# A change to a kernel

A Trainium2 kernel in raw Bass. Each change is traced through the code before it is run; then its result is given, and at the end why.

## The inputs

From the reference program:

~~~python
D_MODEL = 2048
BATCH = 1
SEQ = 256
DEPTH = 2
N_A_LAYERS = DEPTH // 2
N_B_LAYERS = DEPTH - N_A_LAYERS
POOL_WINDOWS = (2, 4, 8, 16)
N_POOL_GROUPS = len(POOL_WINDOWS)
POOL_GROUP_DIM = D_MODEL // N_POOL_GROUPS
HEAD_DIM = 128
N_HEADS = D_MODEL // HEAD_DIM
Q_BLOCK = 128
N_GROUPS = 4
EXPERTS_PER_GROUP = 4
N_EXPERTS = N_GROUPS * EXPERTS_PER_GROUP
TOP_K_IN_GROUP = 2
D_FF_EXPERT = D_MODEL // 4
EPS = 1e-6
kernel_name = "hybrid_pool_stickbreak_hmoe"
_drawn_inputs = setup_inputs
def setup_inputs(seed: int = 0) -> dict:
    key = jax.random.key(seed)
    ks = jax.random.split(key, 20)
    f32 = jnp.float32
    D, C, HD, F = D_MODEL, POOL_GROUP_DIM, HEAD_DIM, D_FF_EXPERT
    def nrm(k, shape, fan_in):
        return jax.random.normal(k, shape, f32) * fan_in ** -0.5
    def gain(k, shape):
        return 1.0 + 0.05 * jax.random.normal(k, shape, f32)
    return {
        "x": jax.random.normal(ks[0], (BATCH, SEQ, D), f32),
        "norm_mix": gain(ks[1], (DEPTH, D)),
        "norm_ffn": gain(ks[2], (DEPTH, D)),
        "pool_w": nrm(ks[3], (N_A_LAYERS, N_POOL_GROUPS, C, C), C),
        "pool_scale": gain(ks[4], (N_A_LAYERS, D)),
        "kv_norm": gain(ks[5], (D,)),
        "w_kv": nrm(ks[6], (D, 2 * D), D),
        "k_norm": gain(ks[7], (HD,)),
        "w_q": nrm(ks[8], (N_B_LAYERS, D, D), D),
        "q_norm": gain(ks[9], (N_B_LAYERS, HD)),
        "w_o": nrm(ks[10], (N_B_LAYERS, D, D), D),
        "moe_w_grp": nrm(ks[11], (DEPTH, D, N_GROUPS), D),
        "moe_b_grp": 0.01 * jax.random.normal(ks[12], (DEPTH, N_GROUPS), f32),
        "moe_w_rt": nrm(ks[13], (DEPTH, N_GROUPS, D, EXPERTS_PER_GROUP), D),
        "moe_b_rt": 0.01 * jax.random.normal(ks[14], (DEPTH, N_GROUPS, EXPERTS_PER_GROUP), f32),
        "moe_w_gate": nrm(ks[15], (DEPTH, N_EXPERTS, D, F), D),
        "moe_w_up": nrm(ks[16], (DEPTH, N_EXPERTS, D, F), D),
        "moe_w_down": nrm(ks[17], (DEPTH, N_EXPERTS, F, D), F),
    }
def setup_inputs(seed=0):
    import zlib
    import numpy as np
    out = dict(_drawn_inputs(seed))
    spreads = {}
    factors = {'k_norm': 3.891, 'q_norm': 3.918, 'moe_b_grp': 5.177, 'moe_b_rt': 4.401}
    for name, (base, spread) in spreads.items():
        noise = np.random.default_rng([zlib.crc32(name.encode()), seed]).standard_normal(out[name].shape)
        drawn = base * np.exp(spread * noise) if base else spread * noise
        out[name] = __import__('jax').numpy.asarray(drawn.astype(out[name].dtype))
    for name, factor in factors.items():
        out[name] = (out[name] * factor).astype(out[name].dtype)
    return out
~~~

## The kernel

This version passes the check below. Parts that the changes do not touch are left out, as marked.

~~~python
from contextlib import ExitStack
import numpy as np
import concourse.bass as bass
from concourse import mybir
F32 = mybir.dt.float32
BF16 = mybir.dt.bfloat16
I32 = mybir.dt.int32
ALU = mybir.AluOpType
ACT = mybir.ActivationFunctionType
AX_X = mybir.AxisListType.X
P = 128
SEQ = 256
D = 2048
NT = SEQ // P
KD = D // P
# ... lines 16 to 21 left out
EXP = 16
EPG = EXP // NG
FF = 512
KF = FF // P
CAP = 64
NPAIR = EXP // 2
NBLK = 4
BLK = D // NBLK
SLOTS = 12
PAIR_SLOTS = 2 * SLOTS
EXTRA = 5
WIDE = SLOTS + EXTRA
PEELED = 2
AHEAD = PEELED * PAIR_SLOTS
# ... lines 36 to 42 left out
C_ID, C_TRI, C_IOTA = 0, 128, 256
# ... lines 44 to 47 left out
C_END = C_ADD + ZC
REACH = 16
BAND = P + REACH + P
V_MIX, V_Q, V_KV, V_FFN, V_HEAD, V_END = 0, 16, 32, 48, 80, 82
# ... lines 52 to 71 left out
def build(nc, x, norm_mix, norm_ffn, pool_w, pool_scale, kv_norm, w_kv, k_norm, w_q, q_norm, w_o,
          w_grp, b_grp, w_rt, b_rt, w_gate, w_up, w_down, table, bands, out):
    with ExitStack() as ctx:
        def sb(name, shape, dt=F32):
            return ctx.enter_context(nc.sbuf_tensor(name, shape, dt))
        def sem(name):
            return ctx.enter_context(nc.semaphore(name))
        ring = sb("ring", [P, SLOTS, 2048])
        resid = sb("resid", [P, NT, D])
        const = sb("const", [P, C_END])
# ... lines 82 to 90 left out
        slot_scale = sb("slot_scale", [CAP, 2, 2])
# ... lines 92 to 98 left out
        ident_b = sb("ident_b", [P, P], BF16)
        KB = 1024
# ... lines 101 to 129 left out
        xg = at(0, "xg", [P, 2, KD, CAP])
        y_hi = at(8 * KB, "y_hi", [P, NBLK, BLK], F32R)
        silu_g = at(16 * KB, "silu_g", [CAP, FF])
        hid = at(18 * KB, "hid", [CAP, FF])
        hidT = at(20 * KB, "hidT", [P, 2, KF, CAP])
        pick = at(22 * KB, "pick", [P, NT, 2, CAP], BF16)
# ... lines 136 to 145 left out
        y_lo = [y_lo012[:, 0, :], y_lo012[:, 1, :], y_lo012[:, 2, :], y_lo3[:, :]]
# ... lines 147 to 157 left out
        last_y_hi = at(56 * KB, "last_y_hi", [P, NBLK, BLK], F32R)
        last_y_lo = at(64 * KB, "last_y_lo", [P, NBLK, BLK], F32R)
        last_putT = at(98 * KB, "last_putT", [P, SEQ], F32R)
        ident = const[:, C_ID:C_ID + P]
# ... lines 162 to 164 left out
        ps = ctx.enter_context(nc.psum_tensor("ps", [P, 8, 512], F32))
# ... lines 166 to 170 left out
        slot_loaded = [sem(f"slot_loaded{j}") for j in range(SLOTS)]
        extra_loaded = [sem(f"extra_loaded{j}") for j in range(EXTRA)]
        slot_read = sem("slot_read")
# ... lines 174 to 187 left out
        xr_act = sem("xr_act")
        xr_dve = sem("xr_dve")
        xs_hi = sem("xs_hi")
        xs_lo = sem("xs_lo")
        unit_hi = sem("unit_hi")
        unit_lo = sem("unit_lo")
        unit_used = sem("unit_used")
        tile0_done = sem("tile0_done")
        scale_loaded = [sem(f"scale_loaded{j}") for j in range(NG)]
        mixed_done = sem("mixed_done")
# ... lines 198 to 204 stand in the diff
        mid_done = [sem(f"mid_done{t}") for t in range(NT)]
        lo_done = [sem(f"lo_done{t}") for t in range(NT)]
        route_mm = sem("route_mm")
        route_act = sem("route_act")
        route_dve = sem("route_dve")
        member_done = sem("member_done")
        pick_done = sem("pick_done")
        side_done = sem("side_done")
        scales_gathered = sem("scales_gathered")
        slot_scale_done = sem("slot_scale_done")
        gathered = sem("gathered")
        xg_done = sem("xg_done")
        quarter_gathered = sem("quarter_gathered")
        quarter_done = sem("quarter_done")
        silu_done = sem("silu_done")
        hid_done = sem("hid_done")
        hid_turned = sem("hid_turned")
        hidT_done = sem("hidT_done")
        putT_done = sem("putT_done")
        y_hi_done = sem("y_hi_done")
        y_lo_done = sem("y_lo_done")
# ... lines 226 to 245 left out
        START_MOE = [NG, NG + MOE_SLOTS + NG * SLOTS + NBLK * 4]
# ... lines 247 to 250 left out
        ADD_BASE = [8, 16 + 8 * NPAIR]
# ... lines 252 to 260 left out
        def slot(n):
            return ring[:, n % SLOTS, :]
        def turn_bank(l, c):
            return 2 * (c % 2) if l else (0, 0, 0, 4)[c]
        def four(n):
            return slot(n).rearrange("p (k c) -> p k c", k=4)
        RING_OF = {}
# ... lines 268 to 274 left out
        def expert_loads_read(l, n):
            return NPAIR * PAIR_SLOTS * l + LOAD_OF[n - START_MOE[l]] + 1
        def when_read(n):
            if n < START_MOE[0]:
                return unit_lo, 2 * n + 2
            if n < START_ATT:
                return slot_read, expert_loads_read(0, n)
# ... lines 282 to 284 left out
                return unit_lo, UNIT_O + 2 * (n - START_O) + 2
            return slot_read, expert_loads_read(1, n)
        def slot_in(eng, n, i=0, per=0):
            eng.wait_ge(slot_loaded[n % SLOTS], 16 * (n // SLOTS + 1) + i * (16 * per // SLOTS))
        w_gate_v = w_gate.rearrange("l e (q p j) f -> l e q p j f", q=NBLK, p=P)
        w_up_v = w_up.rearrange("l e (q p j) f -> l e q p j f", q=NBLK, p=P)
        w_down_v = w_down.rearrange("l e (k p) d -> l e p k d", p=P)
        w_down_cols = w_down.rearrange("l e (k p) (c d) -> l e c p k d", p=P, c=NBLK)
        w_kv_v = w_kv.rearrange("(k p) (b c) -> b p k c", p=P, c=BLK)
        w_q_v = w_q[0].rearrange("(k p) (b c) -> b p k c", p=P, c=BLK)
# ... lines 295 to 309 stand in the diff
            return rest[:, t].rearrange("q (j p) -> q j p", j=4)
        def resid_tiles(t, c):
            return resid[:, t, c * BLK:(c + 1) * BLK].rearrange("q (p j) -> q j p", j=4)
        def resid_top(t, c):
            return resid[:, t, c * BLK:(c + 1) * BLK].bitcast(BF16).rearrange("q (p j h) -> q j p h", j=4, h=2)[:, :, :, 1]
        def rest_top(t):
            return rest[:, t].bitcast(BF16).rearrange("q (j p h) -> q j p h", j=4, h=2)[:, :, :, 1]
        block = ctx.enter_context(nc.Block())
        @block.sync
        def _(sp):
            def load(n, src, dst=None, i=0, per=0):
                if n >= SLOTS:
                    before, value = when_read(n - SLOTS)
                    sp.wait_ge(before, value + i * per * (2 if before is unit_lo else 1))
                sp.dma_start(four(n) if dst is None else dst, src).then_inc(slot_loaded[n % SLOTS], 16)
            def expert_load(l, e, m):
                if m < 8:
                    return (w_gate_v, w_up_v)[m % 2][l, e, m // 2]
                return w_down_v[l, e, :, m - 8, :]
            def ring_view(n, m):
                return four(n) if m < 8 else slot(n)
            def moe(l):
                n0 = START_MOE[l]
                for m in range(AHEAD + PAIR_SLOTS):
                    e, part = m // SLOTS, m % SLOTS
                    if m in EXTRA_OF:
                        j, use = EXTRA_OF[m]
                        if use:
                            sp.wait_ge(slot_read, NPAIR * PAIR_SLOTS * l + m - WIDE + 1)
                        elif j == 0:
                            sp.wait_ge(unit_used, (UNIT_ATT, UNIT_O + 8 * NBLK)[l])
                        elif j == WS_EXTRA:
                            sp.wait_ge(route_mm, 4 * l + 1)
                        row = extra[:, j, :]
                        sp.dma_start(row.rearrange("p (k c) -> p k c", k=4) if part < 8 else row,
                                     expert_load(l, e, part)).then_inc(extra_loaded[j], 16)
                    else:
                        n = n0 + RING_OF[m]
                        load(n, expert_load(l, e, part), ring_view(n, part))
                n1 = n0 + RING_OF[AHEAD]
                def free(i, b, m):
                    sp.wait_ge(slot_read, PAIR_SLOTS * (NPAIR * l + i) + SLOTS * (b - 1) + m + 1)
                with sp.Fori(PEELED + 1, NPAIR - 1) as i:
                    for b in range(2):
                        for m in range(SLOTS):
# ... lines 355 to 376 stand in the diff
                    sp.wait_ge(slot_read, NPAIR * PAIR_SLOTS * (l + 1))
                    def again(e):
                        for q in range(4):
                            for h, w in enumerate((w_gate_v, w_up_v)):
                                sp.dma_start(four(2 * q + h), w[l, e, q]).then_inc(over[l]["loaded"], 16)
                            sp.dma_start(slot(8 + q), w_down_v[l, e, :, q, :]).then_inc(over[l]["loaded"], 16)
                    again(0)
                    with sp.Fori(1, EXP) as e:
                        sp.wait_ge(over[l]["down"], NT * e)
                        again(e)
                    sp.wait_ge(over[l]["down"], NT * EXP)
# ... lines 388 to 390 left out
            sp.dma_start(vec_rows[V_MIX:V_Q + KD, :], norm_mix.rearrange("l (k p) -> (l k) p", p=P)).then_inc(table_loaded, 16)
            sp.dma_start(const[:, 0:C_EARLY], table[:, 0:C_EARLY]).then_inc(table_loaded, 16)
            sp.dma_start(vec_rows[V_KV:V_KV + KD, :], kv_norm.rearrange("(k p) -> k p", p=P)).then_inc(table_loaded, 16)
            sp.dma_start(vec_rows[V_FFN:V_FFN + 2 * KD, :], norm_ffn.rearrange("l (k p) -> (l k) p", p=P)).then_inc(table_loaded, 16)
# ... lines 395 to 397 left out
            sp.dma_start(route_rows[0:KD, :, :], w_grp.rearrange("l (k p) g -> k l (p g)", p=P)).then_inc(route_loaded, 16)
            for l in range(2):
                sp.dma_start(route_rows[KD:5 * KD, l, :], w_rt[l].rearrange("g (k p) e -> (g k) (p e)", p=P)).then_inc(route_loaded, 16)
# ... lines 401 to 404 left out
            for g in range(2):
                sp.dma_start(scale_row[:, g, :], pool_scale[:, g * BLK:(g + 1) * BLK].to_broadcast([P, BLK])).then_inc(scale_loaded[g], 16)
# ... lines 407 to 414 left out
            sp.dma_start(const[:, C_EARLY:C_END], table[:, C_EARLY:C_END]).then_inc(late_loaded, 16)
# ... lines 416 to 421 left out
            for m in range(8):
# ... lines 423 to 425 left out
                else:
                    sp.wait_ge(resid_added, ADD_BASE[1] + 8 * (NPAIR - 1) + m + 1)
                sp.dma_start(out[0, t * P:(t + 1) * P, c * BLK:(c + 1) * BLK],
                             resid[:, t, c * BLK:(c + 1) * BLK]).then_inc(stored, 16)
# ... lines 430 to 479 left out
        def _(act):
# ... lines 481 to 483 left out
            def unit(u, n, h, gain=None, used=True, i=0, per_u=0, per_n=0):
# ... lines 485 to 488 left out
                if gain is None:
                    nc.scalar.activation(dst, four(n)[:, 2 * h:2 * h + 2, :], ACT.Copy).then_inc(unit_hi, 1)
                else:
                    for k in range(2):
                        last = nc.scalar.activation(dst[:, k, :], four(n)[:, 2 * h + k, :], ACT.Copy,
                                                    scale=vecs[:, gain + k:gain + k + 1])
                    last.then_inc(unit_hi, 1)
            def square(l, c, t):
                act.wait_ge(resid_added, (0, ADD_O)[l] + 2 * c + t + 1)
# ... lines 498 to 501 left out
            def first(l, c, t):
                act.wait_ge(resid_added, (0, ADD_O)[l] + 2 * c + t + 1)
                nc.scalar.activation(in_tiles(0, t, c), resid_top(t, c), ACT.Copy).then_inc(hi_done, 1)
# ... lines 505 to 509 left out
            def router_rows(l, c):
                act.wait_ge(turned, TURN_ROUTE[l] + 2 * c + 1)
                nc.scalar.activation(xr[:, 4 * c:4 * c + 2, :],
                                     ps[:, turn_bank(l, c), :].rearrange("p (k t) -> p k t", k=2),
                                     ACT.Copy).then_inc(xr_act, 1)
            def logits_out(l):
                act.wait_ge(route_mm, 4 * l + 1)
                nc.scalar.activation(logitsT[:, :], ps[:, 6, 0:SEQ], ACT.Copy).then_inc(hidT_done, 1)
            def second(l, c, t):
                act.wait_ge(rest_done[t], NBLK * l + c + 1)
                nc.scalar.activation(in_tiles(1, t, c), rest_top(t), ACT.Copy).then_inc(mid_done[t], 1)
            def moe(l, between=None):
                n0 = NPAIR * PAIR_SLOTS * l
# ... lines 523 to 527 left out
                def expert_in(i, b):
                    act.wait_ge(slot_read, n0 + SLOTS * (2 * i + b) + 8)
                    act.wait_ge(slot_scale_done, EXP * l + 2 * i + b + 1)
                    nc.scalar.activation(silu_g[:, :], ps[0:CAP, b, :], ACT.Silu,
                                         scale=slot_scale[:, b, 0:1]).then_inc(silu_done, 1)
                    act.wait_ge(hid_turned, EXP * l + 2 * i + b + 1)
                    nc.scalar.activation(hidT[:, b], ps[:, 1 - b, 0:KF * CAP].rearrange("p (k s) -> p k s", k=KF),
                                         ACT.Copy).then_inc(hidT_done, 1)
                def y_out(b, c, y):
                    h = c % 2
                    nc.scalar.activation(y[CAP * b:CAP * b + CAP, c, :], ps[CAP * h:CAP * h + CAP, 2 + c // 2, :],
                                         ACT.Copy).then_inc(y_hi_done, 1)
                def pair(i):
                    for b in range(2):
                        expert_in(i, b)
                        if b == 0:
                            nc.scalar.activation(putT[:, :], ps[:, 1, SEQ:2 * SEQ], ACT.Copy).then_inc(putT_done, 1)
                        act.wait_ge(slot_read, n0 + SLOTS * (2 * i + b + 1))
                        for c in range(NBLK):
                            y_out(b, c, y_hi)
                with act.Fori(0, NPAIR - 2) as i:
# ... lines 549 to 565 stand in the diff
                        between()
                    act.wait_ge(mix_done, 8 * NPAIR * (l + 1) - 1)
                    nc.scalar.activation(resid[:, 0, 3 * BLK:], ps[:, PUT_BANKS[3][0], :], ACT.Copy).then_inc(row0_added, 1)
                act.wait_ge(route_dve, 3 * (l + 1))
                count = act.value_load(flags[0:1, l:l + 1], min_val=0, max_val=SEQ)
                with act.If(count > CAP):
                    last_pairs()
                    with act.Fori(0, EXP) as e:
                        for t in range(NT):
                            act.wait_ge(over[l]["gu"], NT * e + t + 1)
                            nc.scalar.activation(o_silu[:, :], ps[:, 0, :], ACT.Silu,
                                                 scale=rs[:, t:t + 1]).then_inc(over[l]["silu"], 1)
                            act.wait_ge(over[l]["turned"], NT * e + t + 1)
                            nc.scalar.activation(o_hidT[:, :, :], ps[:, 2, :].rearrange("p (k s) -> p k s", k=KF),
                                                 ACT.Copy).then_inc(over[l]["hidT"], 1)
                    act.wait_ge(over[l]["added"], 4 * NT * EXP)
                    if between is not None:
                        between()
# ... lines 584 to 594 left out
            def pooled_hi(b):
                act.wait_ge(turned, b + 1)
                for k in range(2):
                    last = nc.scalar.activation(xs[:, 0, 2 * b + k, :], ps[:, BAND_BANKS[b], k * SEQ:(k + 1) * SEQ], ACT.Copy,
                                                scale=vecs[:, V_MIX + 2 * b + k:V_MIX + 2 * b + k + 1])
# ... lines 600 to 783 left out
        def _(dve):
# ... lines 785 to 823 left out
            def moe(l, between=None):
                n0 = NPAIR * PAIR_SLOTS * l
                add0 = ADD_BASE[l]
# ... lines 827 to 875 left out
                def tokens_quarter(q):
# ... lines 877 to 881 left out
                    nc.vector.tensor_tensor(
                        xg[:, 0, 4 * q:4 * q + 4, :], ps[:, 6 + q % 2, at:at + 4 * CAP].rearrange("p (k s) -> p k s", k=4),
                        per_feature(ffn_gain[:, l, 4 * q:4 * q + 4], 4, CAP), ALU.mult).then_inc(
                            xg_done if q % 2 else quarter_done, 1)
                def tokens_out(n, b):
                    scales_out(n, b, ps[0:CAP, b, 506:512])
                    for h in range(2):
                        tokens_half(n, b, h)
                G0 = EXP * l
# ... lines 891 to 896 left out
                nc.vector.tensor_tensor(DIFF, TOP2, TOP1, ALU.subtract).then_inc(route_dve, 1)
# ... lines 898 to 916 left out
                step(nc.vector.tensor_tensor(gate_parts[:, :, 0:EXP, 2], gate_rest[:, :, :], gate_parts[:, :, 0:EXP, 1],
                                             ALU.subtract))
                step(nc.vector.tensor_copy(rs_parts[:, :, 0], rs[:, :]))
                step(nc.vector.tensor_tensor(rs_rest[:, :], rs[:, :], rs_parts[:, :, 0], ALU.subtract))
                step(nc.vector.tensor_copy(rs_parts[:, :, 1], rs_rest[:, :]))
                step(nc.vector.tensor_tensor(rs_parts[:, :, 2], rs_rest[:, :], rs_parts[:, :, 1], ALU.subtract))
# ... lines 923 to 926 left out
                tokens_quarter(3)
                scales_out(G0 + 1, 0, FIRST_SCALES)
                dve.wait_ge(route_mm, 4 * l + 4)
                step(nc.vector.tensor_reduce(most[:], ps[:, 5, 0:EXP], AX_X, ALU.max))
                nc.vector.tensor_copy(flags[0:1, l:l + 1], most[0:1, :]).then_inc(route_dve, 1)
                step(nc.vector.scalar_tensor_tensor(out=over_gate[:, :, :], in0=slot_of[:, :, 0:EXP],
                                                    scalar=float(CAP), in1=gate[:, :, 0:EXP], op0=ALU.is_gt, op1=ALU.mult))
                def add_rows(i):
                    for m in range(8):
                        c, t = m // 2, m % 2
# ... lines 937 to 943 stand in the diff
                        dve.wait_ge(silu_done, EXP * l + 2 * i + b + 1)
# ... lines 945 to 971 stand in the diff
                        dve.wait_ge(mix_done, 8 * NPAIR * l + 8 * i + 2 * c + t + 1)
                        rb = resid[:, t, c * BLK:(c + 1) * BLK]
                        nc.vector.tensor_tensor(rb, rb, ps[:, PUT_BANKS[c][t], :], ALU.add).then_inc(resid_added, 2 if c == 3 else 1)
                    last_y(0)
                    last_y(1)
                    last_add(0, 0)
                    last_add(0, 1)
                    last_y(2)
                    last_add(1, 0)
                    last_add(1, 1)
# ... lines 982 to 984 left out
                    if between is not None:
                        between()
                    last_add(3, 1)
                pair(0)
# ... lines 989 to 992 left out
                with dve.If(most_count > CAP):
                    last_pairs()
                    dve.wait_ge(resid_added, add0 + 8 * NPAIR)
                    dve.wait_ge(row0_added, l + 1)
                    for n in range(4 * NT):
                        t, k = n // 4, 4 * (n % 4)
                        dve.wait_ge(over[l]["rows"], n + 1)
                        nc.vector.tensor_tensor(xr[:, k:k + 4, t * P:(t + 1) * P],
                                                ps[:, n, :].rearrange("p (k s) -> p k s", k=4),
                                                per_feature(ffn_gain[:, l, k:k + 4], 4, P),
                                                ALU.mult).then_inc(over[l]["xr"], 1)
                    with dve.Fori(0, EXP) as e:
                        for t in range(NT):
                            dve.wait_ge(over[l]["silu"], NT * e + t + 1)
                            nc.vector.scalar_tensor_tensor(out=o_hid[:, :], in0=ps[:, 1, :], scalar=rs[:, t:t + 1],
                                                           in1=o_silu[:, :], op0=ALU.mult,
                                                           op1=ALU.mult).then_inc(over[l]["hid"], 1)
                            dve.wait_ge(over[l]["down"], NT * e + t + 1)
                            for c in range(NBLK):
                                rb = resid[:, t, c * BLK:(c + 1) * BLK]
                                nc.vector.scalar_tensor_tensor(
                                    out=rb, in0=ps[:, 4 + c, :], scalar=over_gate[:, t, bass.ds(e, 1)],
                                    in1=rb, op0=ALU.mult, op1=ALU.add).then_inc(over[l]["added"], 1)
# ... lines 1016 to 1258 left out
        def _(pe):
            mm = nc.tensor.matmul
            def unit(u, tiles, first, last_unit, free=None, i=0, per_u=0, bank=4):
                pe.wait_ge(unit_lo, u + 1 + i * per_u)
                b = u % UNIT_BUFS
                for t in range(NT):
                    if first and free is not None:
                        free(t)
                    for j, k in enumerate(tiles):
                        cols = slice(t * P, (t + 1) * P)
# ... lines 1269 to 1305 left out
            def keep_clock(n, bank=3):
                for _ in range(n):
                    for c in (0, P):
                        mm(ps[:, bank, c:c + P], counters[:, 1, :], counters[:, 1, :], start=True, stop=True)
            def moe(l, between=None):
                n0 = START_MOE[l]
                add0 = ADD_BASE[l]
# ... lines 1313 to 1320 left out
                before, every = counters[:, 0, :], counters[:, 1, :]
# ... lines 1322 to 1327 left out
                def gather_scales(e, rows=None):
                    for t in range(NT):
                        last = mm(ps[0:CAP, e, 506:512] if rows is None else rows, pick[:, t, e, :], side[:, t, e, :], start=(t == 0),
                                  stop=(t == NT - 1))
                    last.then_inc(scales_gathered, 1)
                def gather(e, tiles):
                    for k in tiles:
                        for s in range(3):
                            for t in range(NT):
                                last = mm(ps[:, 6 + k // 8, (k % 8) * CAP:(k % 8 + 1) * CAP],
                                          parts[:, s, t, k * P:(k + 1) * P], pick[:, t, e, :],
                                          start=(s == 0 and t == 0), stop=(s == 2 and t == NT - 1))
                        if k % 8 == 7:
                            last.then_inc(gathered, 1)
# ... lines 1342 to 1352 left out
                XG = EXP * l
# ... lines 1354 to 1360 left out
                def loaded(i, b, m):
                    if isinstance(i, int) and i < PEELED:
                        nth = PAIR_SLOTS * i + SLOTS * b + m
                        if nth in EXTRA_OF:
                            j, use = EXTRA_OF[nth]
                            pe.wait_ge(extra_loaded[j], 16 * (EXTRA_USES[j] * l + use + 1))
                            return extra[:, j, :]
                        n = n0 + RING_OF[nth]
                        slot_in(pe, n)
                    else:
                        n = n0 + RING_OF[AHEAD] + SLOTS * b + m
                        slot_in(pe, n, i - PEELED, PAIR_SLOTS)
                    return slot(n)
                def put_rows(i, m):
                    c, t = m // 2, m % 2
                    if t == 0:
                        pe.wait_ge(y_lo_done, NBLK * ((EXP + 1) * l + 2 * i + 1) + c + 1)
                    pe.wait_ge(resid_added, add0 + 8 * i + m - 1)
                    mm(ps[:, 4 + t, :], putT[:, t * P:(t + 1) * P], y_hi[:, c, :], start=True, stop=False)
                    mm(ps[:, 4 + t, :], putT[:, t * P:(t + 1) * P], y_lo[c], start=False, stop=True).then_inc(mix_done, 1)
                def put_last(c):
                    done = NBLK * ((EXP + 1) * l + LAST) + 2 * c + 2
                    banks = PUT_BANKS[c]
                    pe.wait_ge(y_lo_done, done)
                    if c == 2:
                        pe.wait_ge(resid_added, add0 + 8 * (NPAIR - 1) + 2)
                    for t in range(NT):
                        mm(ps[:, banks[t], :], last_putT[:, t * P:(t + 1) * P], last_y_hi[:, c, :],
# ... lines 1389 to 1395 stand in the diff
                            pe.wait_ge(xg_done, 2 * (XG + 2 * i + b) + 1)
                        pe.wait_ge(hidT_done, (EXP + 1) * l + 2 * i + b + 1)
# ... lines 1398 to 1419 stand in the diff
                            last.then_inc(slot_read, 2)
# ... lines 1421 to 1465 stand in the diff
                                h = c % 2
# ... lines 1467 to 1481 stand in the diff
                    if between is not None:
                        between()
                    put_last(NBLK - 1)
                pair(0)
                pe.wait_ge(route_dve, 3 * (l + 1))
                count = pe.value_load(flags[0:1, l:l + 1], min_val=0, max_val=SEQ)
                for i in range(1, PEELED):
                    pair(i, i - 1)
                with pe.Fori(PEELED, NPAIR - 2) as i:
# ... lines 1491 to 1497 stand in the diff
                    pe.wait_ge(resid_added, add0 + 8 * NPAIR)
                    pe.wait_ge(row0_added, l + 1)
                    for t in range(NT):
                        for k in range(KD):
                            for part in range(3):
                                last = mm(ps[:, 4 * t + k // 4, (k % 4) * P:(k % 4 + 1) * P],
                                          parts[:, part, t, k * P:(k + 1) * P], ident_b[:, :], start=(part == 0),
                                          stop=(part == 2))
                            if k % 4 == 3:
                                last.then_inc(o["rows"], 1)
                    pe.wait_ge(o["xr"], 4 * NT)
                    with pe.Fori(0, EXP) as e:
                        pe.wait_ge(o["loaded"], 16 * SLOTS * e + 16 * SLOTS)
                        for t in range(NT):
                            for h in range(2):
                                for k in range(KD):
                                    last = mm(ps[:, h, :], xr[:, k, t * P:(t + 1) * P], four(2 * (k // 4) + h)[:, k % 4, :],
                                              start=(k == 0), stop=(k == KD - 1))
                            last.then_inc(o["gu"], 1)
                            pe.wait_ge(o["hid"], NT * e + t + 1)
# ... lines 1518 to 1520 left out
                            pe.wait_ge(o["hidT"], NT * e + t + 1)
# ... lines 1522 to 1525 left out
                            last.then_inc(o["down"], 1)
# ... lines 1527 to 1541 left out
            def route_weights():
                pe.wait_ge(route_loaded, ROUTES)
                for l in range(2):
                    rows = route_rows[:, l, :].rearrange("r (p e) -> r e p", e=4)
# ... lines 1546 to 1673 left out
            def o_unit(j):
                def free(t):
                    if j == 0:
                        pe.wait_ge(proj_out, 6 * NG - 1 + t)
                    else:
                        pe.wait_ge(resid_added, ADD_O + 2 * (j // 8 - 1) + t + 1)
# ... lines 1680 to 1720 left out
~~~

## The check

Each version is built for the chip and then run in the instruction-level simulator with its race detector on. The run must end, and the outputs must be finite and agree with the reference within bounds. A version can fail by a data race, a semaphore race, a deadlock, NaN or inf, wrong values, a read of memory that it has not written, or a refusal by the build. The simulator fills memory that was never written with NaN and refuses most reads of bytes that still belong to an earlier tile.

## Change 1, to the kernel above

~~~diff
--- before.py
+++ after.py
@@ -198,7 +198,6 @@
         mix_done = sem("mix_done")
         resid_added = sem("resid_added")
         row0_added = sem("row0_added")
-        half_loaded = sem("half_loaded")
         dve_step = sem("dve_step")
         hi_done = sem("hi_done")
         rest_done = [sem(f"rest_done{t}") for t in range(NT)]
@@ -295,15 +294,17 @@
         w_o_v = w_o[0].rearrange("(k p) (b c) -> b p k c", p=P, c=BLK)
         pool_w_v = pool_w[0].rearrange("g (k p) c -> g p k c", p=P)
         WARM_START, WARM_BANDS, WARM_ROUTE, WARM_PICK, WARM_UNITS = 56, 16, 16, 6, 4
-        WARM_HIDDEN, WARM_TURNED = 13, 4
         BAND_BANKS = (0, 1, 2, 3, 0, 1, 6, 7)
         TURN_AT = 11
         WS_EXTRA = 3
         MIX_BANKS = (4, 2)
-        PUT_BANKS = ((4, 5), (0, 1), (4, 5), (6, 7))
-        X_BANKS = (0, 1, 2, 3, 0, 1, 6, 7)
+        PUT_BANKS = ((4, 5), (2, 3), (4, 5), (6, 7))
+        X_BANKS = (2, 3, 0, 1, 2, 3, 6, 7)
+        LAST_DOWN = (16, 20)
         HALF = BLK // 2
         LAST = EXP - 1
+        def last_y_ps(c, h):
+            return ps[CAP * h:CAP * h + CAP, 1, 0:HALF] if c % 2 == 0 else ps[CAP * h:CAP * h + CAP, 0, HALF:2 * HALF]
         def in_tiles(s, t, c):
             return parts[:, s, t, c * BLK:(c + 1) * BLK].rearrange("q (j p) -> q j p", j=4)
         def rest_tiles(t):
@@ -355,22 +356,15 @@
                             n = n1 + PAIR_SLOTS + SLOTS * b + m
                             free(i, b, m)
                             sp.dma_start(ring_view(n, m), expert_load(l, 2 * i + b, m)).then_inc(slot_loaded[n % SLOTS], 16)
-                i = NPAIR - 1
-                for b in range(2):
-                    for m in range(SLOTS):
-                        n = n1 + PAIR_SLOTS + SLOTS * b + m
-                        if b == 0 or m < 6:
-                            free(i, b, m)
-                            sp.dma_start(ring_view(n, m), expert_load(l, 2 * i + b, m)).then_inc(slot_loaded[n % SLOTS], 16)
-                        elif m == 6:
-                            free(i, b, m + 1)
-                            for j in (0, 2):
-                                for h, w in enumerate((w_gate_v, w_up_v)):
-                                    sp.dma_start(four(n + h)[:, j:j + 2], w[l, LAST, 3][:, j:j + 2]).then_inc(
-                                        slot_loaded[(n + h) % SLOTS] if j else half_loaded, 16)
-                        elif m > 7:
-                            free(i, b, m)
-                            sp.dma_start(four(n), w_down_cols[l, LAST, m - 8]).then_inc(slot_loaded[n % SLOTS], 16)
+                for p in range(PAIR_SLOTS):
+                    n = n1 + PAIR_SLOTS + p
+                    free(NPAIR - 1, 0, p)
+                    if p < LAST_DOWN[0]:
+                        sp.dma_start(four(n), expert_load(l, LAST - 1 + p // 8, p % 8)).then_inc(slot_loaded[n % SLOTS], 16)
+                    elif p < LAST_DOWN[1]:
+                        sp.dma_start(slot(n), expert_load(l, LAST - 1, p - 8)).then_inc(slot_loaded[n % SLOTS], 16)
+                    else:
+                        sp.dma_start(four(n), w_down_cols[l, LAST, p - LAST_DOWN[1]]).then_inc(slot_loaded[n % SLOTS], 16)
                 sp.wait_ge(route_dve, 3 * (l + 1))
                 count = sp.value_load(flags[0:1, l:l + 1], min_val=0, max_val=SEQ)
                 with sp.If(count > CAP):
@@ -549,17 +543,24 @@
                     pair(i)
                 def last_pairs(between=None):
                     pair(NPAIR - 2)
-                    expert_in(NPAIR - 1, 0)
-                    nc.scalar.activation(last_putT[:, :], ps[:, 1, SEQ:2 * SEQ], ACT.Copy).then_inc(putT_done, 1)
-                    act.wait_ge(slot_read, n0 + SLOTS * LAST)
+                    for b in range(2):
+                        act.wait_ge(slot_read, n0 + SLOTS * (LAST - 1) + 8 * (b + 1))
+                        act.wait_ge(slot_scale_done, EXP * l + LAST + b)
+                        nc.scalar.activation(silu_g[:, :], ps[0:CAP, b, :], ACT.Silu,
+                                             scale=slot_scale[:, b, 0:1]).then_inc(silu_done, 1)
+                        act.wait_ge(hid_turned, EXP * l + LAST + b)
+                        nc.scalar.activation(hidT[:, b], ps[:, 0, 0:KF * CAP].rearrange("p (k s) -> p k s", k=KF),
+                                             ACT.Copy).then_inc(hidT_done, 1)
+                        if b == 0:
+                            nc.scalar.activation(last_putT[:, :], ps[:, 0, SEQ:2 * SEQ], ACT.Copy).then_inc(putT_done, 1)
+                    act.wait_ge(slot_read, n0 + SLOTS * (LAST - 1) + LAST_DOWN[1])
                     for c in range(NBLK):
                         y_out(0, c, last_y_hi)
-                    expert_in(NPAIR - 1, 1)
                     def last_y(c):
                         act.wait_ge(slot_read, n0 + SLOTS * LAST + 8 + c + 1)
                         for h in range(2):
                             nc.scalar.activation(last_y_hi[CAP:2 * CAP, c, h * HALF:(h + 1) * HALF],
-                                                 ps[CAP * h:CAP * h + CAP, 2 + c % 2, 0:HALF], ACT.Copy).then_inc(y_hi_done, 1)
+                                                 last_y_ps(c, h), ACT.Copy).then_inc(y_hi_done, 1)
                     for c in range(NBLK):
                         last_y(c)
                     if between is not None:
@@ -937,7 +938,7 @@
                         dve.wait_ge(mix_done, 8 * NPAIR * l + 8 * i + m + 1)
                         rb = resid[:, t, c * BLK:(c + 1) * BLK]
                         nc.vector.tensor_tensor(rb, rb, ps[:, 4 + t, :], ALU.add).then_inc(resid_added, 1)
-                def pair(i, before=None, hi=y_hi, lo=y_lo, last=False):
+                def pair(i, before=None):
                     if before is not None:
                         add_rows(before)
                     for b in range(2):
@@ -945,27 +946,40 @@
                         nc.vector.scalar_tensor_tensor(out=hid[:, :], in0=ps[CAP:2 * CAP, b, :],
                                                        scalar=slot_scale[:, b, 1:2], in1=silu_g[:, :],
                                                        op0=ALU.mult, op1=ALU.mult).then_inc(hid_done, 1)
-                        if not (last and b):
-                            tokens_out(G0 + 2 * i + 2 + b, 1 - b)
-                        if b == 0 and not last:
+                        tokens_out(G0 + 2 * i + 2 + b, 1 - b)
+                        if b == 0:
                             dve.wait_ge(hid_turned, EXP * l + 2 * i + 1)
                             make_pick(i + 1)
                             make_side(i + 1)
-                        for c in range(0 if last and b else NBLK):
+                        for c in range(NBLK):
                             h = c % 2
                             dve.wait_ge(y_hi_done, NBLK * ((EXP + 1) * l + 2 * i + b) + c + 1)
-                            nc.vector.tensor_tensor(lo[c][CAP * b:CAP * b + CAP, :], ps[CAP * h:CAP * h + CAP, 2 + c // 2, :],
-                                                    hi[CAP * b:CAP * b + CAP, c, :].bitcast(F32),
+                            nc.vector.tensor_tensor(y_lo[c][CAP * b:CAP * b + CAP, :], ps[CAP * h:CAP * h + CAP, 2 + c // 2, :],
+                                                    y_hi[CAP * b:CAP * b + CAP, c, :].bitcast(F32),
                                                     ALU.subtract).then_inc(y_lo_done, 1)
                 def last_pairs(between=None):
                     i = NPAIR - 1
                     pair(i - 1, i - 2)
-                    pair(i, i - 1, last_y_hi, [last_y_lo[:, c, :] for c in range(NBLK)], True)
+                    add_rows(i - 1)
+                    for b in range(2):
+                        dve.wait_ge(silu_done, EXP * l + LAST + b)
+                        if b:
+                            dve.wait_ge(hid_turned, EXP * l + LAST)
+                        nc.vector.scalar_tensor_tensor(out=hid[:, :], in0=ps[CAP:2 * CAP, b, :],
+                                                       scalar=slot_scale[:, b, 1:2], in1=silu_g[:, :],
+                                                       op0=ALU.mult, op1=ALU.mult).then_inc(hid_done, 1)
+                        if b == 0:
+                            tokens_out(G0 + LAST + 1, 1)
+                    for c in range(NBLK):
+                        h = c % 2
+                        dve.wait_ge(y_hi_done, NBLK * ((EXP + 1) * l + LAST - 1) + c + 1)
+                        nc.vector.tensor_tensor(last_y_lo[0:CAP, c, :], ps[CAP * h:CAP * h + CAP, 2 + c // 2, :],
+                                                last_y_hi[0:CAP, c, :].bitcast(F32), ALU.subtract).then_inc(y_lo_done, 1)
                     def last_y(c):
                         for h in range(2):
                             cols = slice(h * HALF, (h + 1) * HALF)
                             dve.wait_ge(y_hi_done, NBLK * ((EXP + 1) * l + LAST) + 2 * c + h + 1)
-                            nc.vector.tensor_tensor(last_y_lo[CAP:2 * CAP, c, cols], ps[CAP * h:CAP * h + CAP, 2 + c % 2, 0:HALF],
+                            nc.vector.tensor_tensor(last_y_lo[CAP:2 * CAP, c, cols], last_y_ps(c, h),
                                                     last_y_hi[CAP:2 * CAP, c, cols].bitcast(F32),
                                                     ALU.subtract).then_inc(y_lo_done, 1)
                     def last_add(c, t):
@@ -1389,7 +1403,7 @@
                            start=not (c == 3 and t == 0), stop=False)
                         mm(ps[:, banks[t], :], last_putT[:, t * P:(t + 1) * P], last_y_lo[:, c, :], start=False,
                            stop=True).then_inc(mix_done, 1)
-                def pair(i, before=None, last_pair=False, between=None):
+                def pair(i, before=None):
                     for b in range(2):
                         quarters = b == 0 and before is None
                         if not quarters:
@@ -1398,22 +1412,13 @@
                         if b == 1:
                             pe.wait_ge(putT_done, NPAIR * l + i + 1)
                         for q in range(4):
-                            halves = last_pair and b == 1 and q == 3
-                            if halves:
-                                n = n0 + RING_OF[AHEAD] + SLOTS * b + 2 * q
-                                both = [four(n), four(n + 1)]
-                            else:
-                                both = [loaded(i, b, 2 * q + h).rearrange("p (k c) -> p k c", k=4) for h in range(2)]
+                            both = [loaded(i, b, 2 * q + h).rearrange("p (k c) -> p k c", k=4) for h in range(2)]
                             if quarters and q % 2 == 0:
                                 pe.wait_ge(quarter_done, 2 * l + q // 2 + 1)
                             elif quarters or q == 2:
                                 pe.wait_ge(xg_done, 2 * (XG + 2 * i + b) + 1 + q // 2)
                             for j in range(4):
                                 k = 4 * q + j
-                                if halves and j == 0:
-                                    pe.wait_ge(half_loaded, 16 * 2 * (l + 1))
-                                elif halves and j == 2:
-                                    both = [loaded(i, b, 2 * q + h).rearrange("p (k c) -> p k c", k=4) for h in range(2)]
                                 for h in range(2):
                                     last = mm(ps[CAP * h:CAP * h + CAP, b, :], xg[:, b, k, :], both[h][:, j, :],
                                               start=(k == 0), stop=(k == KD - 1))
@@ -1421,45 +1426,33 @@
                             if b == 0 and before is not None:
                                 put_rows(before, 2 * q)
                                 put_rows(before, 2 * q + 1)
-                            if b == 1 and last_pair and q == 2:
-                                pe.wait_ge(resid_added, add0 + 8 * (NPAIR - 1))
-                                mm(ps[:, PUT_BANKS[3][0], :], ident, resid[:, 0, 3 * BLK:], start=True, stop=False)
                             if quarters and q == 1:
                                 gather_quarter(2)
                                 gather_quarter(3)
                             if b == 0 and before is None and q == 2:
                                 pe.wait_ge(side_done, PICKS + 1)
                                 gather_scales(0, FIRST_SCALES)
-                        if b == 1 and not last_pair:
+                        if b == 1:
                             pe.wait_ge(pick_done, PICKS + i + 2)
                             pe.wait_ge(side_done, PICKS + i + 2)
-                        if not (b and last_pair):
-                            gather_scales(1 - b)
-                            gather(1 - b, range(TURN_AT))
-                            pe.wait_ge(slot_scale_done, XG + 2 * i + b + 2)
-                        else:
-                            keep_clock(WARM_HIDDEN, 7)
+                        gather_scales(1 - b)
+                        gather(1 - b, range(TURN_AT))
+                        pe.wait_ge(slot_scale_done, XG + 2 * i + b + 2)
                         pe.wait_ge(hid_done, EXP * l + 2 * i + b + 1)
                         if b == 0:
                             for t in range(NT):
                                 mm(ps[:, 1, SEQ + t * P:SEQ + (t + 1) * P], pick[:, t].rearrange("p e s -> p (e s)"),
                                    ident_b[:, :], start=True, stop=True)
-                        elif not last_pair:
+                        else:
                             gather(0, range(TURN_AT, TURN_AT + 1))
                         for k in range(KF):
                             last = nc.tensor.transpose(ps[:, 1 - b, k * CAP:(k + 1) * CAP], hid[:, k * P:(k + 1) * P],
                                                        const[0:CAP, C_ID:C_ID + CAP])
                         last.then_inc(hid_turned, 1)
-                        if not (b and last_pair):
-                            gather(1 - b, range(TURN_AT + b, KD))
-                        else:
-                            keep_clock(WARM_TURNED, 7)
+                        gather(1 - b, range(TURN_AT + b, KD))
                         pe.wait_ge(hidT_done, (EXP + 1) * l + 2 * i + b + 2)
                         if b == 1:
                             pe.wait_ge(y_lo_done, NBLK * ((EXP + 1) * l + 2 * i + 1))
-                        if b and last_pair:
-                            last_down(between)
-                            break
                         for k in range(KF):
                             down = loaded(i, b, 8 + k)
                             for c in range(NBLK):
@@ -1467,15 +1460,64 @@
                                 last = mm(ps[CAP * h:CAP * h + CAP, 2 + c // 2, :], hidT[:, b, k, :],
                                           down[:, c * BLK:(c + 1) * BLK], start=(k == 0), stop=(k == KF - 1))
                             last.then_inc(slot_read, 1)
-                def last_down(between):
+                def last_pair(between):
+                    i = NPAIR - 1
+                    def gate_up_block(b, q):
+                        both = [loaded(i, 0, 8 * b + 2 * q + h).rearrange("p (k c) -> p k c", k=4) for h in range(2)]
+                        for j in range(4):
+                            k = 4 * q + j
+                            for h in range(2):
+                                last = mm(ps[CAP * h:CAP * h + CAP, b, :], xg[:, b, k, :], both[h][:, j, :],
+                                          start=(k == 0), stop=(k == KD - 1))
+                        last.then_inc(slot_read, 2)
+                    def hidden_turned(b):
+                        pe.wait_ge(hid_done, EXP * l + LAST + b)
+                        for t in range(0 if b else NT):
+                            mm(ps[:, 0, SEQ + t * P:SEQ + (t + 1) * P], pick[:, t].rearrange("p e s -> p (e s)"),
+                               ident_b[:, :], start=True, stop=True)
+                        for k in range(KF):
+                            rows = hid[:, k * P:(k + 1) * P]
+                            last = nc.tensor.transpose(ps[:, 0, k * CAP:(k + 1) * CAP], rows, const[0:CAP, C_ID:C_ID + CAP])
+                        last.then_inc(hid_turned, 1)
+                    pe.wait_ge(xg_done, 2 * (XG + LAST - 1) + 1)
+                    pe.wait_ge(hidT_done, (EXP + 1) * l + LAST)
+                    for q in range(4):
+                        if q == 2:
+                            pe.wait_ge(xg_done, 2 * (XG + LAST - 1) + 2)
+                        gate_up_block(0, q)
+                        put_rows(i - 1, 2 * q)
+                        put_rows(i - 1, 2 * q + 1)
+                    gather_scales(1)
+                    gather(1, range(KD))
+                    hidden_turned(0)
+                    pe.wait_ge(slot_scale_done, XG + LAST + 1)
+                    for q in range(4):
+                        if q % 2 == 0:
+                            pe.wait_ge(xg_done, 2 * (XG + LAST) + q // 2 + 1)
+                        gate_up_block(1, q)
+                        if q == 2:
+                            pe.wait_ge(resid_added, add0 + 8 * (NPAIR - 1))
+                            mm(ps[:, PUT_BANKS[3][0], :], ident, resid[:, 0, 3 * BLK:], start=True, stop=False)
+                    pe.wait_ge(hidT_done, (EXP + 1) * l + LAST + 1)
+                    for k in range(KF):
+                        down = loaded(i, 0, LAST_DOWN[0] + k)
+                        for c in range(NBLK):
+                            h = c % 2
+                            last = mm(ps[CAP * h:CAP * h + CAP, 2 + c // 2, :], hidT[:, 0, k, :],
+                                      down[:, c * BLK:(c + 1) * BLK], start=(k == 0), stop=(k == KF - 1))
+                        last.then_inc(slot_read, 1)
+                        if k == 1:
+                            hidden_turned(1)
+                    pe.wait_ge(hidT_done, (EXP + 1) * l + LAST + 2)
+                    pe.wait_ge(putT_done, NPAIR * (l + 1))
                     for c in range(NBLK):
-                        down = loaded(NPAIR - 1, 1, 8 + c).rearrange("p (k c) -> p k c", k=KF)
+                        down = loaded(i, 0, LAST_DOWN[1] + c).rearrange("p (k c) -> p k c", k=KF)
                         if c >= 2:
                             pe.wait_ge(y_lo_done, NBLK * ((EXP + 1) * l + LAST) + 2 * (c - 1))
                         for k in range(KF):
                             for h in range(2):
-                                last = mm(ps[CAP * h:CAP * h + CAP, 2 + c % 2, 0:HALF], hidT[:, 1, k, :],
-                                          down[:, k, h * HALF:(h + 1) * HALF], start=(k == 0), stop=(k == KF - 1))
+                                last = mm(last_y_ps(c, h), hidT[:, 1, k, :], down[:, k, h * HALF:(h + 1) * HALF],
+                                          start=(k == 0), stop=(k == KF - 1))
                         last.then_inc(slot_read, 1)
                         if c:
                             put_last(c - 1)
@@ -1491,7 +1533,7 @@
                     pair(i, i - 1)
                 def last_pairs(between=None):
                     pair(NPAIR - 2, NPAIR - 3)
-                    pair(NPAIR - 1, NPAIR - 2, True, between)
+                    last_pair(between)
                 with pe.If(count > CAP):
                     last_pairs()
                     o = over[l]
~~~

### Trace

**Step 1, the hunks in order.**
- `half_loaded`, `WARM_HIDDEN` and `WARM_TURNED` go.
- `PUT_BANKS[1]` moves from (0,1) to (2,3), and `X_BANKS` swaps 0,1 with 2,3. New: `LAST_DOWN = (16, 20)` and `last_y_ps` (bank 1 columns 0:256, or bank 0 columns 256:512).
- sync: the last pair loads 24 pieces in a new order (gate/up 14, gate/up 15, down 14, down columns 15).
- scalar: the last pair becomes silu and hidT for both experts, then the y copies. putT is read from bank 0.
- vector: the last pair is unrolled, with y of expert 14 moved after both `hid`.
- tensor: `pair` loses its last-pair branches. `last_pair` replaces `last_down`, with transposes and putT in bank 0.

**Step 2, ring order.** Here i = 7 and the pair's base is B = 192l+168. `free(NPAIR - 1, 0, p)` waits for `slot_read` 24(8l+7)−12+p+1. For p=0 that is B−11, the read of pair 6's piece 12, the former owner of the slot. For p=12 it is B+1. For p=23 it is B+12. PE reads gate/up 14 (B+8), gate/up 15 (B+16), down 14 (B+20), then columns 15 (B+24), which matches p. The +2 increments only make an odd threshold pass one piece later. `load` views: p<16 and p≥20 use `four(n)`, and 16–19 use `slot(n)`, as the PE views them.

**Step 3, load counts.** `loaded(i, 0, m)` with m up to 23 gives n = n0+RING_OF[AHEAD]+m, the same n as the former 12b+m. The wait is 16(n//12+1)+32(i−2). Each slot gets two full increments in the last pair. Formerly the split slots also put only one half on `slot_loaded`, so later totals agree. The removed `half_loaded` wait guarded only the half loads, which are gone.

**Step 4, PE entry to the last pair.** `hidT_done` 17l+15 is the logits plus experts 0..13, so ACT has read bank 0. `xg_done` 2(XG+14)+1, then +2 at q=2, equals the old formula. `put_rows(6, ...)` waits on expert 13's `y_lo_done`, up to 4(17l+14). This also frees banks 2,3 for down 14. putT of pair 6 was waited for in that pair.

**Step 5, gathers for expert 15.** `gather(1, range(KD))` overwrites banks 6,7, whose expert 14 tokens were taken out by `xg_done` 2(XG+14)+2. `gather_scales(1)` writes bank 1, whose gate/up of expert 13 was read before `hid_done` in pair 6. DVE runs `tokens_out(G0 + LAST + 1, 1)`, which is G0+16, as before. `gathered` rises twice, as before.

**Step 6, putT moves to bank 0.** Can it destroy gate/up 14? `hidden_turned(0)` waits `hid_done` 16l+15. That follows DVE's read of rows 64:128 and, through `silu_done`, ACT's read of rows 0:64. Bank 1 scales may still be being read by DVE, but PE is in bank 0. `slot_scale_done` XG+16 precedes gate/up 15 in bank 1. No overlap.

**Step 7, second transpose in bank 0.** The old wait `putT_done` at b==1 is gone from this point. Could PE write transposes of expert 15 in bank 0 while ACT still copies `last_putT`? PE waits `hid_done` 16l+16, which needs `silu_done` 16l+16. That silu follows the putT copy on ACT. The Trainium skill's PSUM page calls that queue strict FIFO. Completion by the last instruction is also what `last.then_inc(unit_hi, 1)` uses for two activations. The transposes touch columns 0:256 and putT is in 256:512, so only the bank matters, and the chain separates it. hidT's own read is covered by `hidT_done` 17l+16.

**Step 8, hid and silu_g reuse.** DVE's second `hid` waits `hid_turned` 16l+15. ACT's second silu comes after its own wait for the same value. `hidT[:, 1]` was last read by expert 13's down, earlier on PE. The `slot_scale_done` waits are 16l+15 and 16l+16, as indexed before.

**Step 9, is there a cycle?** ACT waits for `hid_turned` 16l+16 before copying y14. PE issues it after k=1 of down 14 and needs only `hid_done` 16, which rests on gate/up 15 and silu. Down 14's k=2,3 need nothing from ACT. DVE's `tokens_out` needs only the gather, already issued before `hidden_turned(0)`. Its y14 waits come after both `hid`. Pieces 20–23 need only gate/up 15 reads. No cycle.

**Step 10, y of expert 15.** `y_out(0, c, last_y_hi)` waits B+20, and `y_hi_done` 4(17l+14)+c+1 matches DVE. c=0 goes to bank 1, whose gate/up 15 is read by `hid_done` 16. c=1 goes to bank 0, behind `hidT_done` 17l+17 and `putT_done` 8(l+1). c=2 waits `y_lo_done` +2 and c=3 waits +4, each freeing its bank. The h halves lie on partitions 0:64 and 64:128, so different quadrants: neither `start` clears the other's bits, and ACT and DVE on opposite halves do not collide. `last_y` waits B+13+c+8 = B+21+c, less 0 for c: SLOTS*LAST is B+12, so 12+8+c+1 = 21+c, correct.

**Step 11, put banks.** `put_last(0)` uses 4,5, freed by `resid_added` add0+56. `put_last(1)` uses 2,3, where DVE has finished y14, as it precedes `last_y(0)` on DVE. `put_last(2)` has the add0+58 wait. Bank 6 takes the residual only after `xg_done` 2(XG+15)+2, and nothing printed rewrites it before `put_last(3)` accumulates. The removed `keep_clock` wrote bank 7 only.

**Step 12, X_BANKS.** Its users are left out. By name some run in `between`, and the pair swap mirrors that of the put and y banks: X[0], X[1] share `PUT_BANKS[1]`, and X[2], X[3] share the y banks, as before. One difference: bank 0 (y of c=3) is now first of its pair. ACT's `between` runs after all `last_y`, and DVE's after the left-out lines 982–984. Whether another left-out user keeps bank 2 or 3, such as `keep_clock`'s default bank 3, cannot be settled here.

**Step 13, overflow branch.** `last_pairs()` passes no `between`, and the branch then waits add0+64 and `row0_added` before using banks 0–7. All y reads precede those adds.

**Step 14, weighing.** Every printed count and bank closes. The riskiest new access is `hidden_turned(1)` in bank 0, closed by `pe.wait_ge(hid_done, EXP * l + LAST + b)` through ACT's order. The residue is the unseen use of the swapped X banks. The forecast is a pass.

Verdict before the run: it passes the check (chance of passing: 81 in 100).

### Result

The version passed the check. It also gave the right result on a Trainium2 chip.

## Why change 1 passed

A near version failed with a data race:

~~~text
PsumBankConflict: PSUM bank conflict (core 0): Activation READ(ps) and the earlier PE WRITE(ps) both use PSUM bank 0, partitions 0-31, and nothing orders them: the earlier instruction is PE instruction #2845 and engine Activation is only synchronized with PE instructions through #2843.
Prior Instruction I-7373 :  PE Matmult out=[dt.float32@ps_set+384:[[4096, 128], [1, 128]]] in=[dt.bfloat16@ident_b_set:[[128, 128], [1, 128]], dt.bfloat16@pick_78_set+128:[[256, 128], [1, 128]]] start_tensor_calc=True stop_tensor_calc=True tile_size=(128, 128) tile_position=(0, 0) 
[cut]
~~~

From that version to this one:

~~~diff
--- before.py
+++ after.py
@@ -1473,4 +1473,7 @@
                     def hidden_turned(b):
                         pe.wait_ge(hid_done, EXP * l + LAST + b)
+                        for t in range(0 if b else NT):
+                            mm(ps[:, 0, SEQ + t * P:SEQ + (t + 1) * P], pick[:, t].rearrange("p e s -> p (e s)"),
+                               ident_b[:, :], start=True, stop=True)
                         for k in range(KF):
                             rows = hid[:, k * P:(k + 1) * P]
@@ -1488,7 +1491,4 @@
                     gather(1, range(KD))
                     hidden_turned(0)
-                    for t in range(NT):
-                        mm(ps[:, 0, SEQ + t * P:SEQ + (t + 1) * P], pick[:, t].rearrange("p e s -> p (e s)"),
-                           ident_b[:, :], start=True, stop=True)
                     pe.wait_ge(slot_scale_done, XG + LAST + 1)
                     for q in range(4):
~~~

The delicate place is bank 0 for expert 14. PE writes the turned `hid` into columns 0:256 and the `putT` rows into columns 256:512. ACT reads both parts after one wait, `act.wait_ge(hid_turned, EXP * l + LAST + b)`.

That wait covers both writes only because the `putT` matmuls stand before the transposes inside `hidden_turned`, and `last.then_inc(hid_turned, 1)` sits on the last transpose. The Trainium skill's tensor engine page says that matmuls start and complete in program order, and that a transpose is a matmul in transpose mode. The last transpose's increment therefore also means that the `putT` rows have landed. The deciding rule, that two engines on one bank and quadrant must be ordered whatever the columns, is in the message and on the PSUM page.

The near version issued the same two matmuls after `hidden_turned(0)`, behind the increment. The message fits: the write at `ps_set+384` is the t = 1 matmul, #2845, and ACT is synchronized only through #2843, likely the last transpose. The ACT read is not named in the printed part. It is likely the `hidT` or `last_putT` copy, since neither had a wait for those matmuls. In the earlier passing kernel the `putT` matmuls also preceded the transposes in `pair`.

The trace in hindsight. Steps 6 and 7 came nearest to the deciding place. They asked whether the `putT` rows overwrite gate/up 14, and whether expert 15's transposes overtake the copy of `last_putT`. Neither stated that ACT's `hidT` and `last_putT` reads of bank 0 for expert 14 follow the `putT` matmuls, which rests on those matmuls preceding the transpose that carries `hid_turned`. The named riskiest access, `hidden_turned(1)`, is another one; its chain through `hid_done` 16l+16 does hold.

Step 12 rested on left-out users of `X_BANKS`. The pass settles that doubt for the simulated run, and the right result on the chip agrees.

To carry over. When matmuls are moved into a PSUM bank that another engine reads after one semaphore, check that they are issued before the PE instruction carrying that increment, or else behind a PE wait that covers that read, even if their columns differ from the ones it signals.
